# A change to a kernel

A Trainium2 kernel in Tile for eight cores. Each change is traced through the code before it is run; then its result is given, and at the end why.

## The inputs

From the reference program:

~~~python
D_MODEL = 1024
BATCH = 1
SEQ = 256
DEPTH = 1
DEC_BATCH = 1
DEC_SEQ = 512
PAST_LEN = 128
HEAD_DIM = 64
N_HEADS_A = D_MODEL // (2 * HEAD_DIM)
N_HEADS_B = D_MODEL // (2 * HEAD_DIM)
N_KV_B = 2
GQA_GROUP = N_HEADS_B // N_KV_B
WIDTH_A = N_HEADS_A * HEAD_DIM
WIDTH_B = N_HEADS_B * HEAD_DIM
MIX_WIDTH = WIDTH_A + WIDTH_B
KV_WIDTH_B = N_KV_B * HEAD_DIM
IN_COLS = 3 * WIDTH_A + WIDTH_B + 2 * KV_WIDTH_B
DILATED_BRANCHES = ((128, 1), (512, 4), (2048, 16))
WINDOW_B = 128
BLOCK_B = 128
ROPE_THETA = 500000.0
ROPE_DIM = HEAD_DIM // 4
D_FF = 4 * D_MODEL
EPS = 1e-6
NEG_BIG = -1e30
kernel_name = "hymba_dilated_swa_encoder"
_drawn_inputs = setup_float32
def setup_float32(seed: int = 0) -> dict:
    key = jax.random.key(0)
    ks = jax.random.split(key, 16)
    f32 = jnp.float32
    def gain(k, n):
        return 1.0 + 0.01 * jax.random.normal(k, (DEPTH, n), f32)
    return {
        "x_prompt": jax.random.normal(ks[0], (BATCH, SEQ, D_MODEL), f32),
        "x_sample": jax.random.normal(ks[1], (DEC_BATCH, DEC_SEQ, D_MODEL), f32),
        "norm_attn": gain(ks[2], D_MODEL),
        "w_in": jax.random.normal(ks[3], (DEPTH, D_MODEL, IN_COLS), f32) * D_MODEL ** -0.5,
        "q_norm_a": gain(ks[4], HEAD_DIM),
        "k_norm_a": gain(ks[5], HEAD_DIM),
        "q_norm_b": gain(ks[6], HEAD_DIM),
        "k_norm_b": gain(ks[7], HEAD_DIM),
        "sink_b": 0.5 * jax.random.normal(ks[8], (DEPTH, N_HEADS_B), f32),
        "out_norm_a": gain(ks[9], WIDTH_A),
        "out_norm_b": gain(ks[10], WIDTH_B),
        "w_o": jax.random.normal(ks[11], (DEPTH, MIX_WIDTH, D_MODEL), f32) * MIX_WIDTH ** -0.5,
        "norm_mlp": gain(ks[12], D_MODEL),
        "w_up": jax.random.normal(ks[13], (DEPTH, D_MODEL, D_FF), f32) * D_MODEL ** -0.5,
        "w_down": jax.random.normal(ks[14], (DEPTH, D_FF, D_MODEL), f32) * D_FF ** -0.5,
    }
def setup_float32(seed=0):
    import zlib
    import numpy as np
    out = dict(_drawn_inputs(seed))
    spreads = {}
    factors = {'norm_attn': 4.259,
     'q_norm_a': 8.0,
     'k_norm_a': 8.0,
     'q_norm_b': 8.0,
     'k_norm_b': 8.0,
     'sink_b': 8.0,
     'out_norm_a': 8.0,
     'out_norm_b': 8.0,
     'norm_mlp': 7.547}
    for name, (base, spread) in spreads.items():
        noise = np.random.default_rng([zlib.crc32(name.encode()), seed]).standard_normal(out[name].shape)
        drawn = base * np.exp(spread * noise) if base else spread * noise
        out[name] = __import__('jax').numpy.asarray(drawn.astype(out[name].dtype))
    for name, factor in factors.items():
        out[name] = (out[name] * factor).astype(out[name].dtype)
    return out
def setup_inputs():
    return {k: jnp.asarray(v).astype(jnp.bfloat16) for k, v in setup_float32(0).items()}
~~~

## The kernel

This version passes the check below.

~~~python
import numpy as np
from concourse import bass, mybir
from concourse.replica_groups import get_cc_xor_peer_info
F32, F16, BF16, I32 = mybir.dt.float32, mybir.dt.float16, mybir.dt.bfloat16, mybir.dt.uint32
ACTF = mybir.ActivationFunctionType
ALU = mybir.AluOpType
AX = mybir.AxisListType
ENG = mybir.EngineType
EPS = 1e-6
NEG = -30000.0
ARMS = 128
def input_shard_spec():
    return {
        "w_o": (None, None, "hbm"),
        "w_up": (None, None, "hbm"),
        "w_down": (None, None, "hbm"),
    }
def _tables():
    r = np.arange(128)[:, None]
    c = np.arange(128)[None, :]
    ma = np.zeros((128, 7, 128), np.float32)
    for p in range(7):
        d = np.abs(128 * (3 - p) + r - c)
        n = (d <= 64).astype(int) + ((d % 4 == 0) & (d <= 256)) + (d % 16 == 0)
        ma[:, p] = np.where(n > 0, np.log(np.maximum(n, 1)), NEG)
    mb = np.zeros((128, 3, 128), np.float32)
    for p in range(3):
        d = np.abs(128 * (1 - p) + r - c)
        mb[:, p] = np.where(d <= 128, 0.0, NEG)
    ident = np.eye(128, dtype=np.float32)
    consts = np.concatenate([ident, ma.reshape(128, -1), mb.reshape(128, -1)], axis=1).astype(np.float16)
    inv = 500000.0 ** (-np.arange(8, dtype=np.float32) * 2.0 / 16)
    ang = np.arange(512, dtype=np.float32)[:, None] * inv[None, :].astype(np.float32)
    cos = np.concatenate([np.cos(ang), np.cos(ang)], axis=1)
    sin = np.concatenate([np.sin(ang), -np.sin(ang)], axis=1)
    cs = np.stack([cos, sin], axis=1).reshape(4, 128, 2, 16).transpose(1, 0, 2, 3)
    return consts, np.ascontiguousarray(cs.reshape(128, 128), dtype=np.float32)
def kernel(tc, ins, outs):
    nc = tc.nc
    V, S, P, G, Y = nc.vector, nc.scalar, nc.tensor, nc.gpsimd, nc.sync
    ds = bass.ds
    consts_np, cs_np = _tables()
    consts_d = nc.inline_tensor(consts_np, name="consts16")
    cs_d = nc.inline_tensor(cs_np, name="ropetab")
    pid = Y.partition_id()
    par = Y.snap(pid % 2)
    grp = Y.snap(pid // 2)
    kvg = Y.snap(pid // 4)
    groups = [list(range(8))]
    def peer(arm, x):
        return get_cc_xor_peer_info(arm.logical, x, node_id_4=arm.node_id_4)
    def incs(arm, r, q):
        i = get_cc_xor_peer_info(arm.logical - r + q, r ^ q, node_id_4=arm.node_id_4)
        return bin(i.peer_dma_mask).count("1")
    def send(cc, p, dst, src, sem):
        cc.remote_dma(dst, src, remote_sem=sem, pid=p.peer_pid, routing_id=p.peer_routing_id, dma_engine_mask=p.peer_dma_mask)
    with tc.sbuf_pool(name="sb", bufs=1) as sb, tc.sbuf_pool(name="wk", bufs=3) as wk, tc.manual_schedule(), \
            tc.psum_pool(name="psY", bufs=1) as psY:
        def T(shape, dt, name):
            return sb.tile(shape, dt, name=name)
        xs = T([128, 6, 1024], BF16, "xs")
        xT = T([128, 8, 768], BF16, "xT")
        I16 = T([128, 128], F16, "I16")
        ibf = T([128, 128], BF16, "ibf")
        zz = T([128, 512], BF16, "zz")
        one1 = T([1, 128], BF16, "one1")
        rows = T([8, 128], BF16, "rows")
        rows2 = T([16, 128], BF16, "rows2")
        gat = T([128, 8], BF16, "gat")
        cols = T([128, 16], F32, "cols")
        vec = T([1, 4, 64], BF16, "vec")
        snk = T([128, 1], BF16, "snk")
        nsnk = T([128, 1], F32, "nsnk")
        wraw = T([128, 8, 6, 64], BF16, "wraw")
        win = T([128, 8, 384], F16, "win")
        msk = T([128, 1280], F16, "msk")
        MA, MB = msk[:, 0:896], msk[:, 896:1280]
        csab = T([128, 4, 2, 16], F32, "csab")
        rt = T([128, 4, 4, 2, 16], F32, "rt")
        gb = T([128, 4, 64], F32, "gb")
        gcol = T([128, 1], F32, "gcol")
        gk = T([128, 1], F32, "gk")
        qT = T([128, 2, 768], F16, "qT")
        kT = T([128, 768], F16, "kT")
        va = T([128, 6, 2, 64], F16, "va")
        smB = [T([128, 385], F32, "smB%d" % i) for i in range(3)]
        wo = T([128, 8, 512], BF16, "wo")
        wup = T([128, 8, 2048], BF16, "wup")
        wdn = T([128, 32, 512], BF16, "wdn")
        mixd = T([128, 768], F16, "mixd")
        mrp = T([128, 8, 64], F16, "mrp")
        mrs = T([128, 8, 128], F16, "mrs")
        xrp = T([128, 4, 64], BF16, "xrp")
        xrs = T([128, 4, 128], BF16, "xrs")
        x1p_o = T([128, 4, 64], BF16, "x1p_o")
        x1s_o = T([128, 4, 128], BF16, "x1s_o")
        x1p_r = T([128, 4, 64], BF16, "x1p_r")
        x1s_r = T([128, 4, 128], BF16, "x1s_r")
        xgp = T([128, 8, 64], BF16, "xgp")
        xgs = T([128, 8, 128], BF16, "xgs")
        x1sq = T([128, 192], BF16, "x1sq")
        u2 = [T([128, 16, 64], BF16, "u2_p"), T([128, 16, 128], BF16, "u2_s")]
        u2r = [T([128, 16, 64], BF16, "u2r_p"), T([128, 16, 128], BF16, "u2r_s")]
        outp = T([64, 512], BF16, "outp")
        outs_ = T([128, 512], BF16, "outs_")
        blkd = T([128, 128], BF16, "blkd")
        dum = T([128, 1], F32, "dum")
        epsc = T([128, 1], F32, "epsc")
        onesb = T([128, 128], BF16, "onesb")
        msqp = T([128, 8, 64], BF16, "msqp")
        msqs = T([128, 8, 128], BF16, "msqs")
        mxp = T([128, 8, 64], F16, "mxp")
        mxs = T([128, 8, 128], F16, "mxs")
        rsp = T([128, 64], F16, "rsp")
        mgp = T([128, 8, 64], F16, "mgp")
        mgs = T([128, 8, 128], F16, "mgs")
        rss = T([128, 128], F16, "rss")
        ybA = psY.tile([128, 512], F32, name="ybA")
        xp = ins["x_prompt"][0].rearrange("(a p) d -> p a d", p=128)
        xsm = ins["x_sample"][0].rearrange("(a p) d -> p a d", p=128)
        wi = ins["w_in"][0].rearrange("(k p) c -> p k c", p=128)
        V.memset(zz[:], 0.0)
        V.memset(dum[:], 1.0)
        V.memset(epsc[:], EPS)
        V.memset(one1[:], 1.0)
        S.dma_start(out=xs[:, 0], in_=xp[:, 0])
        S.dma_start(out=I16[:], in_=consts_d[:, 0:128])
        S.dma_start(out=rows[:], in_=ins["norm_attn"][0].rearrange("(k p) -> k p", p=128))
        for kh in range(2):
            ks = slice(4 * kh, 4 * kh + 4)
            if kh == 0:
                for b in range(4):
                    Y.dma_start(out=wraw[:, :, b], in_=wi[:, :, ds(pid * 64 + 512 * b, 64)])
                for b in range(2):
                    Y.dma_start(out=wraw[:, :, 4 + b], in_=wi[:, :, ds(kvg * 64 + 2048 + 128 * b, 64)])
        Y.dma_start(out=xs[:, 1], in_=xp[:, 1])
        Y.dma_start(out=xs[:, 2], in_=xsm[:, 0])
        Y.dma_start(out=csab[:], in_=cs_d[:, :].rearrange("p (a b c) -> p a b c", a=4, b=2))
        Y.dma_start(out=xs[:, 3], in_=xsm[:, 1])
        Y.dma_start(out=xs[:, 4:6], in_=xsm[:, 2:4])
        Y.dma_start(out=msk[:], in_=consts_d[:, 128:1408])
        Y.dma_start(out=snk[:], in_=ins["sink_b"][:, ds(pid, 1)].broadcast_to([128, 1]))
        Y.dma_start(out=rows2[0:4], in_=ins["norm_mlp"][0, ds(par * 512, 512)].rearrange("(k p) -> k p", p=128))
        Y.dma_start(out=rows2[4:8], in_=ins["norm_mlp"][0, ds(512 - par * 512, 512)].rearrange("(k p) -> k p", p=128))
        Y.dma_start(out=rows2[8:16, 0:64], in_=ins["out_norm_a"][0].rearrange("(k p) -> k p", p=64))
        Y.dma_start(out=rows2[8:16, 64:128], in_=ins["out_norm_b"][0].rearrange("(k p) -> k p", p=64))
        for i, n in enumerate(["q_norm_a", "q_norm_b", "k_norm_a", "k_norm_b"]):
            G.dma_start(out=vec[:, i], in_=ins[n][:, :])
        wov = ins["w_o"][0].rearrange("(h k p) c -> h p k c", h=2, p=64)
        Y.dma_start(out=wo[0:64], in_=wov[0])
        Y.dma_start(out=wo[64:128], in_=wov[1])
        def load_up(q):
            r0 = (par * 512 if q < 4 else 512 - par * 512) + 128 * (q % 4)
            G.memset(wup[0:1, q, 0:1], 0.0)
            Y.dma_start(out=wup[:, q], in_=ins["w_up"][0, ds(r0, 128), :])
        def load_dn(q):
            G.memset(wdn[0:1, 4 * q, 0:1], 0.0)
            r0 = (par * 2048 if q < 4 else 2048 - par * 2048) + 512 * (q % 4)
            Y.dma_start(out=wdn[:, 4 * q:4 * q + 4], in_=ins["w_down"][0, ds(r0, 512), :].rearrange("(k p) c -> p k c", p=128))
        S.preload_act_table_set("natural_log_exp_and_others")
        S.activation(dum[:], dum[:], ACTF.Exp)
        G.memset(qT[:], 0.0)
        G.memset(blkd[:], 0.0)
        G.memset(blkd[0:64, 0:64], 1.0)
        G.memset(blkd[64:128, 64:128], 1.0)
        G.memset(onesb[:], 1.0)
        psA_cm = tc.psum_pool(name="psA", bufs=2)
        ps = psA_cm.__enter__()
        def warm(n):
            for _ in range(n):
                P.matmul(ybA[:], zz[:, 0:128], zz[:], start=True, stop=True)
        V.tensor_copy(ibf[:], I16[:])
        sst = {}
        hts = {}
        def stL(t):
            tp = ps.tile([128, 8, 128], BF16, name="tp", tag="tp")
            for k in range(8):
                P.transpose(tp[:, k], xs[:, t, 128 * k:128 * k + 128], ibf[:])
            V.tensor_copy(xT[:, :, 128 * t:128 * t + 128], tp[:])
        def stSq(t):
            jx = wk.tile([128, 1024], BF16, name="jx", bufs=2)
            ms = wk.tile([128, 1], F32, name="ms", bufs=4)
            ln = wk.tile([128, 5], F32, name="ln", bufs=4)
            ex = wk.tile([128, 1], F32, name="ex", bufs=4)
            S.activation(jx[:], xs[:, t], ACTF.Square, accum_out=ms[:])
            G.tensor_scalar(ex[:], ms[:], EPS / 1024, EPS * EPS, ALU.mult, ALU.add)
            S.activation(ln[:, 4:5], ms[:], ACTF.Ln, bias=epsc[:], scale=1.0 / 1024)
            sst[t] = {"ln": ln, "ex": ex}
        def stM1(t, groups=((0, 384),)):
            h = ps.tile([128, 512], F32, name="h", tag="hs", bufs=3)
            for c0, c1 in groups:
                for k in range(8):
                    P.matmul(h[:, c0:c1], xT[:, k, 128 * t:128 * t + 128], win[:, k, c0:c1], start=k == 0, stop=k == 7)
            hts[t] = h
        def stH(t):
            h4 = hts[t][:, 0:384].rearrange("p (a b d) -> p a b d", a=2, b=3)
            hsq = wk.tile([128, 2, 2, 64], F32, name="hsq", bufs=2)
            S.activation(hsq[:], h4[:, :, 0:2], ACTF.Square)
            sst[t].update(h4=h4, hsq=hsq)
        def stRd(t):
            sq4 = wk.tile([128, 4], F32, name="sq4")
            V.tensor_reduce(sq4[:], sst[t]["hsq"][:].rearrange("p a b d -> p (a b) d"), AX.X, ALU.add)
            sst[t]["sq4"] = sq4
        def stLE(t):
            d = sst[t]
            rs = wk.tile([128, 5], F32, name="rs")
            S.activation(d["ln"][:, 0:4], d["sq4"][:], ACTF.Ln, bias=d["ex"][:], scale=1.0 / 64)
            S.activation(rs[:], d["ln"][:], ACTF.Exp, scale=-0.5)
            d["rs"] = rs
        def stHr(t):
            d = sst[t]
            pt = t if t < 2 else t - 2
            hr = wk.tile([128, 2, 2, 64], F16, name="hr")
            rs4 = d["rs"][:, 0:4].rearrange("p (a b) -> p a b", a=2).unsqueeze(3).broadcast_to([128, 2, 2, 64])
            V.tensor_tensor(hr[:].rearrange("p b h d -> p h b d"), d["h4"][:, :, 0:2], rs4, ALU.mult)
            S.activation(va[:, t], d["h4"][:, :, 2], ACTF.Copy, scale=d["rs"][:, 4:5])
            hv = hr[:].rearrange("p b h d -> p (b h) d")
            pr = wk.tile([128, 4, 2, 16], F32, name="pr", bufs=2)
            G.tensor_tensor(pr[:], hv[:, :, 0:16].unsqueeze(2).broadcast_to([128, 4, 2, 16]), rt[:, pt], ALU.mult)
            G.tensor_tensor(hv[:, :, 0:8], pr[:, :, 0, 0:8], pr[:, :, 1, 8:16], ALU.add)
            G.tensor_tensor(hv[:, :, 8:16], pr[:, :, 0, 8:16], pr[:, :, 1, 0:8], ALU.add)
            d["hr"] = hr
        def stT(t):
            qk = ps.tile([128, 2, 128], F16, name="qk", tag="o", bufs=2)
            for b in range(2):
                P.transpose(qk[:, b], sst[t]["hr"][:, b].rearrange("p h d -> p (h d)"), I16[:])
            sst[t]["qk"] = qk
        def stG(t):
            qk = sst[t]["qk"]
            sl = slice(128 * t, 128 * t + 128)
            V.tensor_scalar(qT[0:64, 0, sl], qk[0:64, 0], gcol[0:64], None, ALU.mult)
            V.tensor_scalar(qT[64:128, 1, sl], qk[64:128, 0], gcol[64:128], None, ALU.mult)
            V.tensor_copy(kT[:, sl], qk[:, 1])
        units = [(0, hb, i) for i in range(2) for hb in range(2)] + [(1, hb, i) for i in range(4) for hb in range(2)]
        ust = {}
        def geo(u):
            seq, hb, i = units[u]
            t0, n = (0, 2) if seq == 0 else (2, 4)
            js = list(range(n)) if hb == 0 else [j for j in range(n) if abs(i - j) <= 1]
            return seq, hb, i, t0, js, 128 * len(js)
        def stS(u):
            seq, hb, i, t0, js, w = geo(u)
            s = ps.tile([128, 512], F32, name="s", tag="hs", bufs=3)
            qs = slice(128 * (t0 + i), 128 * (t0 + i) + 128)
            P.matmul(s[:, 0:w], qT[:, hb, qs], kT[:, 128 * (t0 + js[0]):128 * (t0 + js[-1]) + 128], start=True, stop=True)
            ust[u] = {"s": s}
        def stR(u):
            seq, hb, i, t0, js, w = geo(u)
            s = ust[u]["s"]
            mk, mid = (MA, 3) if hb == 0 else (MB, 1)
            p0 = mid - i + js[0]
            nm = wk.tile([128, 1], F32, name="nm", bufs=4)
            if hb == 0:
                sm = wk.tile([128, 512], F32, name="sm", bufs=2)
                V.tensor_tensor_reduce(sm[:, 0:w], s[:, 0:w], mk[:, 128 * p0:128 * p0 + w], -1.0, 60000.0, ALU.add, ALU.min, nm[:])
                ust[u].update(nm=nm, sm=sm[:, 0:w], lo=1)
            else:
                sm = smB[(u // 2) % 3]
                V.tensor_tensor_reduce(sm[:, 1:1 + w], s[:, 0:w], mk[:, 128 * p0:128 * p0 + w], -1.0, nsnk[:], ALU.add, ALU.min, nm[:])
                ust[u].update(nm=nm, sm=sm[:, 0:1 + w], lo=0)
        def stE(u):
            seq, hb, i, t0, js, w = geo(u)
            l = wk.tile([128, 1], F32, name="l", bufs=4)
            pe = wk.tile([128, 514], F16, name="pe")
            S.activation(pe[:, ust[u]["lo"]:1 + w], ust[u]["sm"], ACTF.Exp, bias=ust[u]["nm"][:], scale=-1.0, accum_out=l[:])
            ust[u].update(l=l, pe=pe)
        def stN(u):
            rl = wk.tile([128, 1], F32, name="rl", bufs=4)
            V.reciprocal(rl[:], ust[u]["l"][:])
            ust[u]["rl"] = rl
        def stX(u):
            seq, hb, i, t0, js, w = geo(u)
            pT = ps.tile([128, 512], F16, name="pT", tag="tp")
            pe = ust[u]["pe"]
            for x in range(len(js)):
                P.transpose(pT[:, 128 * x:128 * x + 128], pe[:, 1 + 128 * x:129 + 128 * x], I16[:])
            ust[u]["pT"] = pT
        def stC(u):
            seq, hb, i, t0, js, w = geo(u)
            pts = wk.tile([128, 512], F16, name="pts")
            V.tensor_copy(pts[:, 0:w], ust[u]["pT"][:, 0:w])
            ust[u]["pts"] = pts
        def stP(u):
            seq, hb, i, t0, js, w = geo(u)
            pts = ust[u]["pts"]
            if hb == 0:
                ust[u]["o"] = ps.tile([128, 2, 64], F32, name="o", tag="o", bufs=2)
                ust[u]["om"] = wk.tile([128, 2, 64], F16, name="om", bufs=2)
            else:
                ust[u]["o"], ust[u]["om"] = ust[u - 1]["o"], ust[u - 1]["om"]
            o = ust[u]["o"]
            for x, j in enumerate(js):
                P.matmul(
                    o[:, hb], pts[:, 128 * x:128 * x + 128], va[:, t0 + j, hb],
                    start=x == 0, stop=x == len(js) - 1,
                )
        def stO(u):
            seq, hb, i, t0, js, w = geo(u)
            S.activation(ust[u]["om"][:, hb], ust[u]["o"][:, hb], ACTF.Copy, scale=ust[u]["rl"][:])
        def stMT(u):
            seq, hb, i, t0, js, w = geo(u)
            mt = ps.tile([128, 128], F16, name="mt", tag="o", bufs=2)
            P.transpose(mt[:], ust[u]["om"][:].rearrange("p a b -> p (a b)"), I16[:])
            S.copy(mixd[:, 128 * (t0 + i):128 * (t0 + i) + 128], mt[:])
        def send_prompt():
            for arm in tc.SwitchCoreId([ENG.Pool], n=ARMS):
                r = arm.logical % 8
                for d in range(8):
                    q = (r + d) % 8
                    send(cc, peer(arm, r ^ q), mrp[:, r], mixd[:, 64 * (q // 2):64 * (q // 2) + 64], sems[0])
        def send_sample(i):
            for arm in tc.SwitchCoreId([ENG.Pool], n=ARMS):
                r = arm.logical % 8
                for q in (2 * i, 2 * i + 1):
                    send(cc, peer(arm, r ^ q), mrs[:, r], mixd[:, 256 + 128 * i:384 + 128 * i], sems[1])
        def wait_all(sem, dst):
            for arm in tc.SwitchCoreId([ENG.Pool], n=ARMS):
                r = arm.logical % 8
                cc.wait_inc(sem, sum(incs(arm, r, q) for q in range(8)), acquire=[dst])
        def send_pair(dst, src, sem):
            for arm in tc.SwitchCoreId([ENG.Pool], n=ARMS):
                send(cc, peer(arm, 1), dst, src, sem)
        def norm(n, msq, dst):
            nst = ps.tile([128, 128], F32, name="nst", tag="o", bufs=2)
            for c in range(8):
                P.matmul(nst[:, 0:n], blkd[:], msq[:, c], start=c == 0, stop=c == 7)
            nl = wk.tile([128, 128], F32, name="nl", bufs=2)
            S.activation(nl[:, 0:n], nst[:, 0:n], ACTF.Ln, bias=epsc[:], scale=1.0 / 512)
            S.activation(dst[:], nl[:, 0:n], ACTF.Exp, scale=-0.5)
        def setup0():
            ct = ps.tile([128, 8], BF16, name="ct", tag="o", bufs=2)
            P.transpose(ct[:], rows[:], ibf[0:8, 0:8])
            V.tensor_copy(gat[:], ct[:])
        def setup0b():
            pv = ps.tile([128, 512], F32, name="pv", tag="o", bufs=2)
            P.matmul(pv[:, 0:256], one1[:], vec[:].rearrange("p a b -> p (a b)"), start=True, stop=True)
            P.matmul(pv[:, 256:257], vec[:, 0:2].rearrange("p a b -> p (a b)"), one1[:, 0:1], start=True, stop=True)
            P.matmul(pv[:, 257:258], vec[:, 2:4].rearrange("p a b -> p (a b)"), one1[:, 0:1], start=True, stop=True)
            S.copy(gb[:].rearrange("p a b -> p (a b)"), pv[:, 0:256])
            S.copy(gk[:], pv[:, 257:258])
            V.tensor_scalar(gcol[:], pv[:, 256:257], gk[:], 0.125, ALU.mult, ALU.mult)
            for h in range(2):
                V.memset(gcol[64 * h:64 * h + 16], 0.125)
        def setup_rt(i):
            G.tensor_tensor(
                rt[:, i], gb[:, :, 0:16].unsqueeze(2).broadcast_to([128, 4, 2, 16]),
                csab[:, i].unsqueeze(1).broadcast_to([128, 4, 2, 16]), ALU.mult,
            )
        def setup1():
            ct = ps.tile([128, 16], BF16, name="ct2", tag="o", bufs=2)
            P.transpose(ct[:], rows2[:], ibf[0:16, 0:16])
            V.tensor_copy(cols[:], ct[:])
            V.tensor_scalar(nsnk[:], snk[:], -1.0, None, ALU.mult)
            for b in range(3):
                V.tensor_scalar(smB[b][:, 0:1], snk[:], -1.0, None, ALU.mult)
        warm(6)
        setup0()
        def scale_win(b):
            V.tensor_tensor(
                win[:, :, 64 * b:64 * b + 64], wraw[:, :, b], gat[:].unsqueeze(2).broadcast_to([128, 8, 64]), ALU.mult
            )
        stSq(0)
        scale_win(0)
        stL(0)
        for b in range(1, 6):
            scale_win(b)
        warm(11)
        setup0b()
        setup_rt(0)
        setup_rt(1)
        warm(2)
        stM1(0, ((0, 320), (320, 384)))
        stL(1)
        upq = {1: [0], 2: [1, 2], 3: [3], 4: [4], 5: [5, 6], 6: [7]}
        NU = len(units)
        for k in range(1, 6):
            if k >= 3:
                stG(k - 3)
            stH(k - 1)
            stRd(k - 1)
            if k + 1 < 6:
                stL(k + 1)
            stSq(k)
            stLE(k - 1)
            stHr(k - 1)
            if k == 1:
                setup_rt(2)
                setup_rt(3)
            for q in upq.get(k, []):
                load_up(q)
            stM1(k)
            if k >= 2:
                stT(k - 2)
            if k == 4:
                setup1()
            if k == 5:
                stS(0)
                stS(1)
        cc_cm = tc.collective(
            replica_groups=groups, shared_outs=[mrp[:], mrs[:], x1p_r[:], x1s_r[:], u2r[0][:], u2r[1][:], xs[:]], sems=13
        )
        cc = cc_cm.__enter__()
        sems = cc.sems
        NZ = 3
        plan = {9: 0, 11: 1, 13: 2, 14: 3}
        gml = cols[:, 0:8]
        gmlp = gml[:, 0:4].unsqueeze(2).broadcast_to([128, 4, 64])
        zp = []
        stH(5)
        stR(0)
        stRd(5)
        stE(0)
        stG(3)
        stLE(5)
        stHr(5)
        load_up(7)
        stT(4)
        stX(0)
        stR(1)
        stC(0)
        stN(0)
        stE(1)
        stS(2)
        stP(0)
        stG(4)
        stX(1)
        stO(0)
        stR(2)
        stC(1)
        stN(1)
        stE(2)
        stS(3)
        stT(5)
        stP(1)
        stG(5)
        stO(1)
        Y.dma_start(out=xrp[:], in_=xT[:, ds(par * 4, 4), ds(grp * 64, 64)])
        Y.dma_start(out=xrs[:], in_=xT[:, ds(par * 4, 4), ds(grp * 128 + 256, 128)])
        stR(3)
        stS(4)
        for u in range(3, NU + 3):
            if u - 1 < NU:
                stX(u - 1)
            if u + 2 < NU:
                stS(u + 2)
            if u >= 4 and u - 2 < NU:
                stP(u - 2)
            if u < NU:
                stE(u)
            if u + 1 < NU:
                stR(u + 1)
            if u - 1 < NU:
                stC(u - 1)
                stN(u - 1)
            if u >= 4 and u - 2 < NU:
                stO(u - 2)
            if u >= 4 and u % 2 == 0:
                stMT(u - 3)
                if u == 6:
                    send_prompt()
                if u >= 8:
                    send_sample((u - 8) // 2)
            elif u == 3:
                pass
            if u in plan:
                load_dn(plan[u])
            if u == 8:
                wait_all(sems[0], mrp[:])
                G.tensor_tensor(mgp[:], mrp[:], cols[:, 8:16].unsqueeze(2).broadcast_to([128, 8, 64]), ALU.mult)
            if u == 10:
                V.tensor_tensor(msqp[:], mrp[:], mrp[:], ALU.mult)
            if u == 11:
                norm(64, msqp, rsp)
            if u == 12:
                V.tensor_tensor(mxp[:], mgp[:], rsp[:].unsqueeze(1).broadcast_to([128, 8, 64]), ALU.mult)
        ybB = ps.tile([128, 512], F32, name="ybB", tag="o", bufs=2)
        yp = ybB[:, 256:512].rearrange("p (m t) -> p m t", m=4)
        ysh = [ybA[:, 0:256].rearrange("p (m t) -> p m t", m=2), ybB[:, 0:256].rearrange("p (m t) -> p m t", m=2)]
        P.matmul(ybB[:, 256:512], ibf[:], xrp[:].rearrange("p m t -> p (m t)"), start=True, stop=False)
        for m in range(4):
            for c in range(8):
                P.matmul(yp[:, m], wo[:, c, 128 * m:128 * m + 128], mxp[:, c], start=False, stop=m == 3 and c == 7)
        V.tensor_copy(x1p_o[:], yp)
        V.tensor_tensor(xgp[:, 0:4], x1p_o[:], gmlp, ALU.mult)
        wait_all(sems[1], mrs[:])
        S.activation(msqs[:, 4:8], mrs[:, 4:8], ACTF.Square)
        V.tensor_tensor(msqs[:, 0:4], mrs[:, 0:4], mrs[:, 0:4], ALU.mult)
        for c in range(8):
            V.tensor_scalar(mgs[:, c], mrs[:, c], cols[:, 8 + c:9 + c], None, ALU.mult)
        send_pair(x1p_r[:], x1p_o[:], sems[2])
        xrsf = xrs[:].rearrange("p m t -> p (m t)")
        P.matmul(ybA[:, 0:256], ibf[:], xrsf[:, 0:256], start=True, stop=False)
        P.matmul(ybB[:, 0:256], ibf[:], xrsf[:, 256:512], start=True, stop=False)
        norm(128, msqs, rss)
        for h in range(2):
            zp.append(ps.tile([128, 512], F32, name="zp", tag="hs", bufs=3))
            P.matmul(zp[h][:], zz[:, 0:128], zz[:], start=True, stop=False)
        def up_p(h, half, m0=0, m1=8):
            for mm in range(m0, m1):
                m = 8 * h + mm
                for k in range(4 * half, 4 * half + 4):
                    P.matmul(
                        zp[h][:, 64 * mm:64 * mm + 64], wup[:, k, 128 * m:128 * m + 128], xgp[:, k],
                        start=False, stop=half == 1 and mm == 7 and k == 7,
                    )
        up_p(0, 0, 0, 4)
        up_p(0, 0, 4, 8)
        up_p(1, 0)
        load_dn(4)
        load_dn(5)
        cc.wait_inc(sems[2], 16, acquire=[x1p_r[:]])
        V.tensor_tensor(xgp[:, 4:8], x1p_r[:], gml[:, 4:8].unsqueeze(2).broadcast_to([128, 4, 64]), ALU.mult)
        up_p(0, 1)
        for c2 in range(4):
            c0 = 2 * c2
            V.tensor_tensor(mxs[:, c0:c0 + 2], mgs[:, c0:c0 + 2], rss[:].unsqueeze(1).broadcast_to([128, 2, 128]), ALU.mult)
            for c in (c0, c0 + 1):
                for m in range(4):
                    last = m % 2 == 1 and c == 7
                    P.matmul(ysh[m // 2][:, m % 2], wo[:, c, 128 * m:128 * m + 128], mxs[:, c], start=False, stop=last)
        up_p(1, 1)
        for h in range(2):
            q = 1 - h
            S.copy(x1s_o[:, 2 * h:2 * h + 2], ysh[h])
            V.tensor_tensor(
                xgs[:, 2 * q:2 * q + 2], ysh[q], gml[:, 2 * q:2 * q + 2].unsqueeze(2).broadcast_to([128, 2, 128]), ALU.mult
            )
        send_pair(x1s_r[:], x1s_o[:], sems[3])
        cc.wait_inc(sems[3], 16, acquire=[x1s_r[:]])
        zs = {}
        ztags = [("tp", 2), ("tp", 2), ("hs", 3), ("hs", 3), ("hs", 3)]
        zn = [0]
        def ztile():
            tag, nb = ztags[zn[0] % 5]
            zn[0] += 1
            return ps.tile([128, 128], F32, name="z", tag=tag, bufs=nb)
        def up_half(m, half):
            if half == 0:
                zs[m] = ztile()
            for k in range(4 * half, 4 * half + 4):
                P.matmul(zs[m][:], wup[:, k, 128 * m:128 * m + 128], xgs[:, k], start=k == 0, stop=k == 7)
        for m in range(NZ):
            up_half(m, 0)
        for k in range(4):
            V.tensor_scalar(xgs[:, 4 + k], x1s_r[:, k], gml[:, 4 + k:5 + k], None, ALU.mult)
        for h in range(2):
            rl = wk.tile([128, 512], F32, name="relp", bufs=2)
            S.activation(rl[:], zp[h][:], ACTF.Relu)
            V.tensor_tensor(u2[0][:, 8 * h:8 * h + 8].rearrange("p m t -> p (m t)"), zp[h][:], rl[:], ALU.mult)
        load_dn(6)
        load_dn(7)
        sqp = [T([128, 4, 64], F32, "sqp%d" % i) for i in range(2)]
        sqs = [T([128, 4, 128], F32, "sqs%d" % i) for i in range(2)]
        sqjobs = []
        for sq, own, oth in ((sqp, x1p_o, x1p_r), (sqs, x1s_o, x1s_r)):
            sqjobs += [
                (sq[0][:], own[:], own[:], ALU.mult),
                (sq[1][:], oth[:], oth[:], ALU.mult),
                (sq[0][:], sq[0][:], sq[1][:], ALU.add),
                (sq[1][:, 0:2], sq[0][:, 0:2], sq[0][:, 2:4], ALU.add),
                (x1sq[:, 0:64] if sq is sqp else x1sq[:, 64:192], sq[1][:, 0], sq[1][:, 1], ALU.add),
            ]
        send_pair(u2r[0][:], u2[0][:], sems[12])
        for m in range(16):
            if m >= NZ:
                up_half(m, 0)
            up_half(m, 1)
            rl = wk.tile([128, 128], F32, name="rel")
            S.activation(rl[:], zs[m][:], ACTF.Relu)
            V.tensor_tensor(u2[1][:, m], zs[m][:], rl[:], ALU.mult)
            if 1 <= m <= 10:
                G.tensor_tensor(*sqjobs[m - 1])
            if m % 4 == 3:
                c = m // 4
                send_pair(u2r[1][:, 4 * c:4 * c + 4], u2[1][:, 4 * c:4 * c + 4], sems[4 + c])
        cc.wait_inc(sems[12], 16, acquire=[u2r[0][:]])
        for c in range(4):
            cc.wait_inc(sems[4 + c], 16, acquire=[u2r[1][:, 4 * c:4 * c + 4]])
        ss2 = ps.tile([128, 512], F32, name="ss2", tag="o", bufs=2)
        r2a = T([128, 192], F32, "r2a")
        r2 = T([128, 192], F32, "r2")
        yd = {}
        def dn(m, part, ks):
            if (m, part) not in yd:
                yd[m, part] = ztile()[:, 0:128 if part else 64]
            for k in ks:
                src = u2[part][:, k] if k < 16 else u2r[part][:, k - 16]
                P.matmul(yd[m, part], wdn[:, k, 128 * m:128 * m + 128], src, start=k == 0, stop=k == 31)
        op = outs[0][0].rearrange("(t p) (a c) -> p t a c", p=128, a=2)
        os = outs[1][0].rearrange("(t p) (a c) -> p t a c", p=128, a=2)
        fv = xs[:].rearrange("p t (a c) -> p t a c", a=2)
        def fin_a(m, part):
            n = 128 if part else 64
            t1 = wk.tile([128, 128], F32, name="t1")
            ob = wk.tile([128, 128], BF16, name="ob")
            V.tensor_tensor(t1[:, 0:n], yd[m, part], r2[:, 64:192] if part else r2[:, 0:64], ALU.mult)
            V.tensor_tensor(ob[:, 0:n], t1[:, 0:n], x1s_o[:, m] if part else x1p_o[:, m], ALU.add)
            return ob
        def fin_b(m, part, ob):
            n = 128 if part else 64
            tr = ps.tile([128, 128], BF16, name="tr", tag="o", bufs=2)
            P.transpose(tr[0:n], ob[:, 0:n], ibf[:])
            (S.copy if m % 2 else V.tensor_copy)((outs_ if part else outp)[:, 128 * m:128 * m + 128], tr[0:n])
        def fin_send(h, part):
            fs = slice(256 * h, 256 * h + 256)
            sem = sems[8 + 2 * part + h]
            for arm in tc.SwitchCoreId([ENG.Pool], n=ARMS):
                r = arm.logical % 8
                c0 = 512 * (r % 2) + 256 * h
                g = r // 2
                if part:
                    send(cc, peer(arm, r), xs[:, 2 + g, c0:c0 + 256], outs_[:, fs], sem)
                else:
                    send(cc, peer(arm, r), xs[64 * (g % 2):64 * (g % 2) + 64, g // 2, c0:c0 + 256], outp[:, fs], sem)
                if r == 0:
                    cc.wait_inc(sem, sum(incs(arm, 0, q) for q in range(8)), acquire=[xs[:]])
            for a in range(2):
                e = S if a and h == 1 and not part else Y
                if part:
                    e.dma_start(out=os[:, :, a, fs], in_=fv[:, 2:6, a, fs])
                else:
                    e.dma_start(out=op[:, :, a, fs], in_=fv[:, 0:2, a, fs])
        lo, hi = range(0, 16), range(16, 32)
        dn(0, 1, lo)
        dn(1, 1, lo)
        dn(0, 1, range(16, 24))
        P.matmul(ss2[:, 0:192], onesb[:], x1sq[:], start=True, stop=True)
        S.activation(r2a[:], ss2[:, 0:192], ACTF.Ln, bias=epsc[:], scale=1.0 / 1024)
        S.activation(r2[:], r2a[:], ACTF.Exp, scale=-1.0)
        dn(0, 1, range(24, 32))
        dn(1, 1, hi)
        seq = [(m, 1) for m in range(4)] + [(m, 0) for m in range(4)]
        ob0 = fin_a(0, 1)
        ob1 = fin_a(1, 1)
        pend = [((0, 1), ob0), ((1, 1), ob1)]
        for m, part in seq[2:]:
            nk = 20 if part else 26
            dn(m, part, range(0, nk))
            for (pm, pp), ob in pend:
                fin_b(pm, pp, ob)
                if pm % 2:
                    fin_send(pm // 2, pp)
            dn(m, part, range(nk, 32))
            pend = [((m, part), fin_a(m, part))]
        for (pm, pp), ob in pend:
            fin_b(pm, pp, ob)
            fin_send(pm // 2, pp)
        cc_cm.__exit__(None, None, None)
        psA_cm.__exit__(None, None, None)
~~~

## The check

Each version is built for the chip and then run in the instruction-level simulator with its race detector on. The run must end, and the outputs must be finite and agree with the reference within bounds. A version can fail by a data race, a semaphore race, a deadlock, NaN or inf, wrong values, a read of memory that it has not written, or a refusal by the build. The simulator fills memory that was never written with NaN and refuses most reads of bytes that still belong to an earlier tile. Tile gives a tile its slot at its first write; tiles of one tag take their slots in the order in which the code first writes them, while other ready work may be reordered; a deadlock over slots is found when the kernel is built. The race detector takes semaphore waits and drains, with what follows from them, as order. Queue order serves between TensorE's matmuls and transposes, except in the row-tile case below; on another engine it does not order a compute instruction's write after an earlier compute instruction's read, whatever the distance. It also counts as data races, when nothing orders them, two engines on one PSUM bank and 32-partition quadrant, reads included; two matmuls from different row tiles of one tiling mode into one bank and quadrant; and two Pool instructions in which different Q7 cores both read or both write the same 16 partitions, the cores being counted from each operand's start partition. A wait on an engine's compute instruction covers its earlier compute instructions. Most reads of SBUF or PSUM bytes last written under another tensor's name are refused, padding included.

## Change 1, to the kernel above

~~~diff
--- before.py
+++ after.py
@@ -98,7 +98,10 @@
         x1s_r = T([128, 4, 128], BF16, "x1s_r")
         xgp = T([128, 8, 64], BF16, "xgp")
         xgs = T([128, 8, 128], BF16, "xgs")
-        x1sq = T([128, 192], BF16, "x1sq")
+        x1q = T([128, 2, 4, 192], BF16, "x1q")
+        x1h = T([128, 4, 192], BF16, "x1h")
+        gat_p = [T([128, 2, 2, 256], BF16, "gat_p%d" % i) for i in range(2)]
+        gat_s = [T([128, 4, 2, 256], BF16, "gat_s%d" % i) for i in range(2)]
         u2 = [T([128, 16, 64], BF16, "u2_p"), T([128, 16, 128], BF16, "u2_s")]
         u2r = [T([128, 16, 64], BF16, "u2r_p"), T([128, 16, 128], BF16, "u2r_s")]
         outp = T([64, 512], BF16, "outp")
@@ -153,10 +156,11 @@
             r0 = (par * 512 if q < 4 else 512 - par * 512) + 128 * (q % 4)
             G.memset(wup[0:1, q, 0:1], 0.0)
             Y.dma_start(out=wup[:, q], in_=ins["w_up"][0, ds(r0, 128), :])
-        def load_dn(q):
-            G.memset(wdn[0:1, 4 * q, 0:1], 0.0)
-            r0 = (par * 2048 if q < 4 else 2048 - par * 2048) + 512 * (q % 4)
-            Y.dma_start(out=wdn[:, 4 * q:4 * q + 4], in_=ins["w_down"][0, ds(r0, 512), :].rearrange("(k p) c -> p k c", p=128))
+        def load_dn(*qs):
+            for q in qs:
+                G.memset(wdn[0:1, 2 * q, 0:1], 0.0)
+                r0 = (par * 2048 if q < 8 else 2048 - par * 2048) + 256 * (q % 8)
+                Y.dma_start(out=wdn[:, 2 * q:2 * q + 2], in_=ins["w_down"][0, ds(r0, 256), :].rearrange("(k p) c -> p k c", p=128))
         S.preload_act_table_set("natural_log_exp_and_others")
         S.activation(dum[:], dum[:], ACTF.Exp)
         G.memset(qT[:], 0.0)
@@ -178,7 +182,7 @@
                 P.transpose(tp[:, k], xs[:, t, 128 * k:128 * k + 128], ibf[:])
             V.tensor_copy(xT[:, :, 128 * t:128 * t + 128], tp[:])
         def stSq(t):
-            jx = wk.tile([128, 1024], BF16, name="jx", bufs=2)
+            jx = wk.tile([128, 1024], BF16, name="jx", bufs=1)
             ms = wk.tile([128, 1], F32, name="ms", bufs=4)
             ln = wk.tile([128, 5], F32, name="ln", bufs=4)
             ex = wk.tile([128, 1], F32, name="ex", bufs=4)
@@ -365,11 +369,11 @@
         for b in range(1, 6):
             scale_win(b)
         warm(11)
+        stM1(0, ((0, 320), (320, 384)))
         setup0b()
         setup_rt(0)
         setup_rt(1)
-        warm(2)
-        stM1(0, ((0, 320), (320, 384)))
+        stSq(1)
         stL(1)
         upq = {1: [0], 2: [1, 2], 3: [3], 4: [4], 5: [5, 6], 6: [7]}
         NU = len(units)
@@ -380,7 +384,8 @@
             stRd(k - 1)
             if k + 1 < 6:
                 stL(k + 1)
-            stSq(k)
+            if k + 1 < 6:
+                stSq(k + 1)
             stLE(k - 1)
             stHr(k - 1)
             if k == 1:
@@ -388,56 +393,62 @@
                 setup_rt(3)
             for q in upq.get(k, []):
                 load_up(q)
+            if k == 5:
+                stT(3)
+                stS(0)
             stM1(k)
-            if k >= 2:
+            if 2 <= k < 5:
                 stT(k - 2)
             if k == 4:
                 setup1()
-            if k == 5:
-                stS(0)
-                stS(1)
         cc_cm = tc.collective(
-            replica_groups=groups, shared_outs=[mrp[:], mrs[:], x1p_r[:], x1s_r[:], u2r[0][:], u2r[1][:], xs[:]], sems=13
+            replica_groups=groups, shared_outs=[mrp[:], mrs[:], x1p_r[:], x1s_r[:], u2r[0][:], u2r[1][:], *[g[:] for g in gat_p + gat_s]], sems=13
         )
         cc = cc_cm.__enter__()
         sems = cc.sems
         NZ = 3
-        plan = {9: 0, 11: 1, 13: 2, 14: 3}
+        plan = {6: 0, 8: 1, 10: 2, 12: 3}
         gml = cols[:, 0:8]
         gmlp = gml[:, 0:4].unsqueeze(2).broadcast_to([128, 4, 64])
         zp = []
+        stG(3)
+        stR(0)
         stH(5)
-        stR(0)
+        stE(0)
         stRd(5)
-        stE(0)
-        stG(3)
+        stS(1)
+        stR(1)
         stLE(5)
+        stT(4)
+        stE(1)
+        stG(4)
+        stX(0)
         stHr(5)
         load_up(7)
-        stT(4)
-        stX(0)
-        stR(1)
         stC(0)
         stN(0)
-        stE(1)
         stS(2)
+        stR(2)
+        stX(1)
         stP(0)
-        stG(4)
-        stX(1)
-        stO(0)
-        stR(2)
         stC(1)
         stN(1)
         stE(2)
-        stS(3)
+        stO(0)
         stT(5)
-        stP(1)
         stG(5)
-        stO(1)
         Y.dma_start(out=xrp[:], in_=xT[:, ds(par * 4, 4), ds(grp * 64, 64)])
         Y.dma_start(out=xrs[:], in_=xT[:, ds(par * 4, 4), ds(grp * 128 + 256, 128)])
+        stP(1)
+        stS(3)
         stR(3)
+        stO(1)
         stS(4)
+        yp = ybA[:, 256:512].rearrange("p (m t) -> p m t", m=4)
+        def wo_prompt(m0, m1):
+            for m in range(m0, m1):
+                for c in range(8):
+                    P.matmul(yp[:, m], wo[:, c, 128 * m:128 * m + 128], mxp[:, c], start=False, stop=m == 3 and c == 7)
         for u in range(3, NU + 3):
             if u - 1 < NU:
                 stX(u - 1)
@@ -460,38 +471,24 @@
                     send_prompt()
                 if u >= 8:
                     send_sample((u - 8) // 2)
-            elif u == 3:
-                pass
             if u in plan:
                 load_dn(plan[u])
-            if u == 8:
+            if u == 7:
                 wait_all(sems[0], mrp[:])
+                G.tensor_tensor(msqp[:], mrp[:], mrp[:], ALU.mult)
                 G.tensor_tensor(mgp[:], mrp[:], cols[:, 8:16].unsqueeze(2).broadcast_to([128, 8, 64]), ALU.mult)
+            if u == 9:
+                norm(64, msqp, rsp)
             if u == 10:
-                V.tensor_tensor(msqp[:], mrp[:], mrp[:], ALU.mult)
+                G.tensor_tensor(mxp[:], mgp[:], rsp[:].unsqueeze(1).broadcast_to([128, 8, 64]), ALU.mult)
             if u == 11:
-                norm(64, msqp, rsp)
+                P.matmul(ybA[:, 256:512], ibf[:], xrp[:].rearrange("p m t -> p (m t)"), start=True, stop=False)
             if u == 12:
-                V.tensor_tensor(mxp[:], mgp[:], rsp[:].unsqueeze(1).broadcast_to([128, 8, 64]), ALU.mult)
-        ybB = ps.tile([128, 512], F32, name="ybB", tag="o", bufs=2)
-        yp = ybB[:, 256:512].rearrange("p (m t) -> p m t", m=4)
-        ysh = [ybA[:, 0:256].rearrange("p (m t) -> p m t", m=2), ybB[:, 0:256].rearrange("p (m t) -> p m t", m=2)]
-        P.matmul(ybB[:, 256:512], ibf[:], xrp[:].rearrange("p m t -> p (m t)"), start=True, stop=False)
-        for m in range(4):
-            for c in range(8):
-                P.matmul(yp[:, m], wo[:, c, 128 * m:128 * m + 128], mxp[:, c], start=False, stop=m == 3 and c == 7)
-        V.tensor_copy(x1p_o[:], yp)
-        V.tensor_tensor(xgp[:, 0:4], x1p_o[:], gmlp, ALU.mult)
-        wait_all(sems[1], mrs[:])
-        S.activation(msqs[:, 4:8], mrs[:, 4:8], ACTF.Square)
-        V.tensor_tensor(msqs[:, 0:4], mrs[:, 0:4], mrs[:, 0:4], ALU.mult)
-        for c in range(8):
-            V.tensor_scalar(mgs[:, c], mrs[:, c], cols[:, 8 + c:9 + c], None, ALU.mult)
-        send_pair(x1p_r[:], x1p_o[:], sems[2])
-        xrsf = xrs[:].rearrange("p m t -> p (m t)")
-        P.matmul(ybA[:, 0:256], ibf[:], xrsf[:, 0:256], start=True, stop=False)
-        P.matmul(ybB[:, 0:256], ibf[:], xrsf[:, 256:512], start=True, stop=False)
-        norm(128, msqs, rss)
+                wo_prompt(0, 4)
+                V.tensor_copy(x1p_o[:], yp)
+                V.tensor_tensor(xgp[:, 0:4], x1p_o[:], gmlp, ALU.mult)
+                send_pair(x1p_r[:], x1p_o[:], sems[2])
+        load_dn(4, 5)
         for h in range(2):
             zp.append(ps.tile([128, 512], F32, name="zp", tag="hs", bufs=3))
             P.matmul(zp[h][:], zz[:, 0:128], zz[:], start=True, stop=False)
@@ -503,76 +500,91 @@
                         zp[h][:, 64 * mm:64 * mm + 64], wup[:, k, 128 * m:128 * m + 128], xgp[:, k],
                         start=False, stop=half == 1 and mm == 7 and k == 7,
                     )
-        up_p(0, 0, 0, 4)
-        up_p(0, 0, 4, 8)
+        up_p(0, 0)
         up_p(1, 0)
-        load_dn(4)
-        load_dn(5)
+        zb = []
+        def zbank(tag, nb):
+            z = ps.tile([128, 512], F32, name="z", tag=tag, bufs=nb)
+            P.matmul(z[:], zz[:, 0:128], zz[:], start=True, stop=False)
+            zb.append(z)
+        zbank("tp", 2)
+        zbank("tp", 2)
         cc.wait_inc(sems[2], 16, acquire=[x1p_r[:]])
+        load_dn(6, 7)
         V.tensor_tensor(xgp[:, 4:8], x1p_r[:], gml[:, 4:8].unsqueeze(2).broadcast_to([128, 4, 64]), ALU.mult)
+        wait_all(sems[1], mrs[:])
+        load_dn(8, 9, 10, 11)
         up_p(0, 1)
-        for c2 in range(4):
-            c0 = 2 * c2
+        S.activation(msqs[:, 4:8], mrs[:, 4:8], ACTF.Square)
+        V.tensor_tensor(msqs[:, 0:4], mrs[:, 0:4], mrs[:, 0:4], ALU.mult)
+        for c in range(8):
+            V.tensor_scalar(mgs[:, c], mrs[:, c], cols[:, 8 + c:9 + c], None, ALU.mult)
+        norm(128, msqs, rss)
+        zbank("hs", 3)
+        ybB = ps.tile([128, 512], F32, name="ybB", tag="o", bufs=2)
+        ysh = [ybA[:, 0:256].rearrange("p (m t) -> p m t", m=2), ybB[:, 0:256].rearrange("p (m t) -> p m t", m=2)]
+        xrsf = xrs[:].rearrange("p m t -> p (m t)")
+        P.matmul(ybA[:, 0:256], ibf[:], xrsf[:, 0:256], start=True, stop=False)
+        P.matmul(ybB[:, 0:256], ibf[:], xrsf[:, 256:512], start=True, stop=False)
+        for c0 in (0, 2, 4, 6):
             V.tensor_tensor(mxs[:, c0:c0 + 2], mgs[:, c0:c0 + 2], rss[:].unsqueeze(1).broadcast_to([128, 2, 128]), ALU.mult)
-            for c in (c0, c0 + 1):
-                for m in range(4):
-                    last = m % 2 == 1 and c == 7
-                    P.matmul(ysh[m // 2][:, m % 2], wo[:, c, 128 * m:128 * m + 128], mxs[:, c], start=False, stop=last)
+        zbank("o", 2)
+        for c, ms_ in [(c, range(4)) for c in range(6)] + [(6, (0, 1)), (7, (0, 1)), (6, (2, 3)), (7, (2, 3))]:
+            for m in ms_:
+                P.matmul(
+                    ysh[m // 2][:, m % 2], wo[:, c, 128 * m:128 * m + 128], mxs[:, c], start=False, stop=m % 2 == 1 and c == 7
+                )
         up_p(1, 1)
+        S.copy(x1s_o[:, 0:2], ysh[0])
+        V.tensor_tensor(xgs[:, 2:4], ysh[1], gml[:, 2:4].unsqueeze(2).broadcast_to([128, 2, 128]), ALU.mult)
+        S.copy(x1s_o[:, 2:4], ysh[1])
+        V.tensor_tensor(xgs[:, 0:2], ysh[0], gml[:, 0:2].unsqueeze(2).broadcast_to([128, 2, 128]), ALU.mult)
+        send_pair(x1s_r[:], x1s_o[:], sems[3])
+        load_dn(12, 13)
+        cc.wait_inc(sems[3], 16, acquire=[x1s_r[:]])
+        load_dn(14, 15)
+        def up_half(m, ks, last=False):
+            for k in ks:
+                P.matmul(
+                    zb[m // 4][:, 128 * (m % 4):128 * (m % 4) + 128], wup[:, k, 128 * m:128 * m + 128], xgs[:, k],
+                    start=False, stop=last and m % 4 == 3 and k == ks[-1],
+                )
+        for m in range(16):
+            up_half(m, (2, 3, 0, 1))
         for h in range(2):
-            q = 1 - h
-            S.copy(x1s_o[:, 2 * h:2 * h + 2], ysh[h])
-            V.tensor_tensor(
-                xgs[:, 2 * q:2 * q + 2], ysh[q], gml[:, 2 * q:2 * q + 2].unsqueeze(2).broadcast_to([128, 2, 128]), ALU.mult
-            )
-        send_pair(x1s_r[:], x1s_o[:], sems[3])
-        cc.wait_inc(sems[3], 16, acquire=[x1s_r[:]])
-        zs = {}
-        ztags = [("tp", 2), ("tp", 2), ("hs", 3), ("hs", 3), ("hs", 3)]
+            rl = wk.tile([128, 512], F32, name="relp", bufs=2)
+            S.activation(rl[:], zp[h][:], ACTF.Relu)
+            V.tensor_tensor(u2[0][:, 8 * h:8 * h + 8].rearrange("p m t -> p (m t)"), zp[h][:], rl[:], ALU.mult)
+        send_pair(u2r[0][:], u2[0][:], sems[12])
+        for k in range(4):
+            V.tensor_scalar(xgs[:, 4 + k], x1s_r[:, k], gml[:, 4 + k:5 + k], None, ALU.mult)
+        sqj = [
+            lambda: (S.activation(x1q[:, 0, :, 0:64], x1p_o[:], ACTF.Square), S.activation(x1q[:, 1, :, 0:64], x1p_r[:], ACTF.Square)),
+            lambda: S.activation(x1q[:, 0, :, 64:192], x1s_o[:], ACTF.Square),
+            lambda: S.activation(x1q[:, 1, :, 64:192], x1s_r[:], ACTF.Square),
+            lambda: (
+                V.tensor_tensor(x1h[:], x1q[:, 0], x1q[:, 1], ALU.add),
+                V.tensor_tensor(x1h[:, 0:2], x1h[:, 0:2], x1h[:, 2:4], ALU.add),
+            ),
+        ]
+        for c in range(4):
+            for m in range(4 * c, 4 * c + 4):
+                up_half(m, (4, 5, 6, 7), True)
+            for hh in ((0, 512),) if c < 3 else ((0, 256), (256, 512)):
+                rl = wk.tile([128, 512], F32, name="relp", bufs=2)
+                sl = slice(*hh)
+                S.activation(rl[:, sl], zb[c][:, sl], ACTF.Relu)
+                V.tensor_tensor(
+                    u2[1][:, 4 * c:4 * c + 4].rearrange("p m t -> p (m t)")[:, sl], zb[c][:, sl], rl[:, sl], ALU.mult
+                )
+            sqj[c]()
+            send_pair(u2r[1][:, 4 * c:4 * c + 4], u2[1][:, 4 * c:4 * c + 4], sems[4 + c])
+        ztags = [("hs", 3), ("hs", 3), ("hs", 3), ("tp", 2), ("tp", 2)]
         zn = [0]
         def ztile():
             tag, nb = ztags[zn[0] % 5]
             zn[0] += 1
-            return ps.tile([128, 128], F32, name="z", tag=tag, bufs=nb)
-        def up_half(m, half):
-            if half == 0:
-                zs[m] = ztile()
-            for k in range(4 * half, 4 * half + 4):
-                P.matmul(zs[m][:], wup[:, k, 128 * m:128 * m + 128], xgs[:, k], start=k == 0, stop=k == 7)
-        for m in range(NZ):
-            up_half(m, 0)
-        for k in range(4):
-            V.tensor_scalar(xgs[:, 4 + k], x1s_r[:, k], gml[:, 4 + k:5 + k], None, ALU.mult)
-        for h in range(2):
-            rl = wk.tile([128, 512], F32, name="relp", bufs=2)
-            S.activation(rl[:], zp[h][:], ACTF.Relu)
-            V.tensor_tensor(u2[0][:, 8 * h:8 * h + 8].rearrange("p m t -> p (m t)"), zp[h][:], rl[:], ALU.mult)
-        load_dn(6)
-        load_dn(7)
-        sqp = [T([128, 4, 64], F32, "sqp%d" % i) for i in range(2)]
-        sqs = [T([128, 4, 128], F32, "sqs%d" % i) for i in range(2)]
-        sqjobs = []
-        for sq, own, oth in ((sqp, x1p_o, x1p_r), (sqs, x1s_o, x1s_r)):
-            sqjobs += [
-                (sq[0][:], own[:], own[:], ALU.mult),
-                (sq[1][:], oth[:], oth[:], ALU.mult),
-                (sq[0][:], sq[0][:], sq[1][:], ALU.add),
-                (sq[1][:, 0:2], sq[0][:, 0:2], sq[0][:, 2:4], ALU.add),
-                (x1sq[:, 0:64] if sq is sqp else x1sq[:, 64:192], sq[1][:, 0], sq[1][:, 1], ALU.add),
-            ]
-        send_pair(u2r[0][:], u2[0][:], sems[12])
-        for m in range(16):
-            if m >= NZ:
-                up_half(m, 0)
-            up_half(m, 1)
-            rl = wk.tile([128, 128], F32, name="rel")
-            S.activation(rl[:], zs[m][:], ACTF.Relu)
-            V.tensor_tensor(u2[1][:, m], zs[m][:], rl[:], ALU.mult)
-            if 1 <= m <= 10:
-                G.tensor_tensor(*sqjobs[m - 1])
-            if m % 4 == 3:
-                c = m // 4
-                send_pair(u2r[1][:, 4 * c:4 * c + 4], u2[1][:, 4 * c:4 * c + 4], sems[4 + c])
+            return ps.tile([128, 128], F32, name="yd", tag=tag, bufs=nb)
         cc.wait_inc(sems[12], 16, acquire=[u2r[0][:]])
         for c in range(4):
             cc.wait_inc(sems[4 + c], 16, acquire=[u2r[1][:, 4 * c:4 * c + 4]])
@@ -588,7 +600,6 @@
                 P.matmul(yd[m, part], wdn[:, k, 128 * m:128 * m + 128], src, start=k == 0, stop=k == 31)
         op = outs[0][0].rearrange("(t p) (a c) -> p t a c", p=128, a=2)
         os = outs[1][0].rearrange("(t p) (a c) -> p t a c", p=128, a=2)
-        fv = xs[:].rearrange("p t (a c) -> p t a c", a=2)
         def fin_a(m, part):
             n = 128 if part else 64
             t1 = wk.tile([128, 128], F32, name="t1")
@@ -604,38 +615,39 @@
         def fin_send(h, part):
             fs = slice(256 * h, 256 * h + 256)
             sem = sems[8 + 2 * part + h]
+            gt = (gat_s if part else gat_p)[h]
             for arm in tc.SwitchCoreId([ENG.Pool], n=ARMS):
                 r = arm.logical % 8
-                c0 = 512 * (r % 2) + 256 * h
                 g = r // 2
                 if part:
-                    send(cc, peer(arm, r), xs[:, 2 + g, c0:c0 + 256], outs_[:, fs], sem)
+                    send(cc, peer(arm, r), gt[:, g, r % 2], outs_[:, fs], sem)
                 else:
-                    send(cc, peer(arm, r), xs[64 * (g % 2):64 * (g % 2) + 64, g // 2, c0:c0 + 256], outp[:, fs], sem)
+                    send(cc, peer(arm, r), gt[64 * (g % 2):64 * (g % 2) + 64, g // 2, r % 2], outp[:, fs], sem)
                 if r == 0:
-                    cc.wait_inc(sem, sum(incs(arm, 0, q) for q in range(8)), acquire=[xs[:]])
+                    cc.wait_inc(sem, sum(incs(arm, 0, q) for q in range(8)), acquire=[gt[:]])
             for a in range(2):
                 e = S if a and h == 1 and not part else Y
-                if part:
-                    e.dma_start(out=os[:, :, a, fs], in_=fv[:, 2:6, a, fs])
-                else:
-                    e.dma_start(out=op[:, :, a, fs], in_=fv[:, 0:2, a, fs])
+                e.dma_start(out=(os if part else op)[:, :, a, fs], in_=gt[:, :, a])
         lo, hi = range(0, 16), range(16, 32)
-        dn(0, 1, lo)
-        dn(1, 1, lo)
-        dn(0, 1, range(16, 24))
-        P.matmul(ss2[:, 0:192], onesb[:], x1sq[:], start=True, stop=True)
+        dn(0, 1, range(0, 12))
+        dn(1, 1, range(0, 12))
+        dn(0, 1, range(12, 16))
+        dn(1, 1, range(12, 16))
+        for j in range(2):
+            P.matmul(ss2[:, 0:192], onesb[:], x1h[:, j], start=j == 0, stop=j == 1)
+        dn(2, 1, lo)
         S.activation(r2a[:], ss2[:, 0:192], ACTF.Ln, bias=epsc[:], scale=1.0 / 1024)
         S.activation(r2[:], r2a[:], ACTF.Exp, scale=-1.0)
-        dn(0, 1, range(24, 32))
+        dn(0, 1, hi)
         dn(1, 1, hi)
         seq = [(m, 1) for m in range(4)] + [(m, 0) for m in range(4)]
         ob0 = fin_a(0, 1)
         ob1 = fin_a(1, 1)
         pend = [((0, 1), ob0), ((1, 1), ob1)]
         for m, part in seq[2:]:
+            k0 = 16 if (m, part) == (2, 1) else 0
             nk = 20 if part else 26
-            dn(m, part, range(0, nk))
+            dn(m, part, range(k0, nk))
             for (pm, pp), ob in pend:
                 fin_b(pm, pp, ob)
                 if pm % 2:
~~~

### Trace

1. Hunks in order.
- `x1sq` becomes `x1q`, `x1h`; four gather tiles `gat_p`, `gat_s` are new.
- `load_dn` takes several q, 256 rows each.
- `jx` has 1 buffer.
- `stM1(0)` moves before `setup0b`; `stSq` runs a tile earlier; `warm(2)` goes.
- At k=5 `stT(3)`, `stS(0)` precede `stM1(5)`.
- `shared_outs` swaps `xs` for the gather tiles; the prologue is reordered.
- Prompt norm, mixing and w_o move to u=7 to 12, and `yp` moves into `ybA`.
- The up projection of the sample accumulates in four banks `zb`.
- The squares move to ACT and V.
- `ztags` changes; the final gather goes to `gt`; the `dn` order changes.

2. SBUF space, with 32-byte padding per tile.
- `xs` to `nsnk`: 27552. Through `va`: 52192. `smB` 3*1568: 56896. `wo`, `wup`, `wdn`: 130624. `mixd` to `xgs`: 142912.
- New tiles: 3072+1536+4096+8192, giving 159808. `u2`, `u2r`: 172096. `outp` to `rss`: 184320. `r2a`, `r2`: 185856.
- Pool `wk`: `jx` 2048, `ms`/`ln`/`ex` 384, `hsq` 2048, `sq4`/`rs` 192, `hr` 1536, `pr` 1024, `nm`/`l`/`rl` 384, `sm` 4096, `pe` 3*1056=3168, `pts` 3072, `om` 512, `nl` 1024, `relp` 4096, `t1` 1536, `ob` 768. Sum 25888.
- Total 211744. The Trainium skill (SBUF) gives about 208 KiB usable. It fits with about 1,200 bytes over; a second `jx` buffer would not have fitted.

3. `load_dn`. The plan gives q=0..3 at u=6, 8, 10, 12; the later calls give 4,5 / 6,7 / 8..11 / 12,13 / 14,15. Each q fills `wdn[:, 2 * q:2 * q + 2]`. q=7 reads row par*2048+1792, k 14 and 15; q=8 begins the other half at k=16. All 32 k are written once, and the DMA follows its memset by tile dependency.

4. `stSq` one ahead. Calls are 0, 1, then 2..5 from k=1..4. At k, `ln` of k-1, k and k+1 are live, within 4. `jx` has only ACT writers and no reader. Closed.

5. Tag "hs", 3 slots: h0..h4, s0, h5, s1, s2, s3, s4. s0 reuses h2's slot (`stHr(2)`, k=3), h5 takes h3's, s1 takes h4's (`stHr(4)` at k=5), s2 takes s0's after `stR(0)`, s3 takes s1's after `stR(1)`. In the loop `stS(u+2)` needs `stR(u-1)`, one trip earlier. The last is s11 at u=9, so zp0, zp1 and zb[2] find free slots.

6. Tag "o", 2 slots: ct, pv, qk0, qk1, qk2, ct2, qk3, qk4, o0, qk5.
- qk3 needs ct2, read in `setup1`. qk4 needs `stG(2)`, at the start of k=5. o0 needs `stG(3)`, which is now first after the loop. qk5 needs `stG(4)`, written before `stP(0)`.
- u=4: o2 and mt take the slots freed by `stG(5)` and `stO(1)`.
- u=9: `nst` comes after `stO(7)`, so o6 is free.
- At the tail the order is mt11, nst, ybB, zb[3], ss2, tr. zb[3] needs nst read by Ln, and `norm(128, msqs, rss)` precedes it; ss2 needs ybB read by the `x1s_o`/`xgs` instructions. No cycle.

7. Tag "tp" and `ztile`: zb[0], zb[1] follow the last pT, copied by `stC(11)`. The yd order is hs, hs, hs, tp, tp, hs, hs, hs. The sixth, (1,0), needs `fin_a(0, 1)`; the eighth, (3,0), needs `fin_a` of (2,1). Both precede in code. PSUM banks: 2+3+2+1 = 8.

8. Does `ybA` lose partial sums? At u=11 `start=True` opens columns 256:512, and u=12 adds 32 matmuls and reads `yp` to `x1p_o`. The later `P.matmul(ybA[:, 0:256], ... start=True` clears the bank's bits by the zero region that the Trainium skill (PSUM) describes, but the data of `yp` has already been consumed, and Tile orders the write after V's same-bank read. For `ysh`, c=7 is last for each m. The `zb` banks are zeroed with `start=True`, then only added to. These close.

9. Pool operands. `G.tensor_tensor(msqp...)` and those that write `mgp` and `mxp` read `mrp`, `mgp`, `rsp`, `cols`: all SBUF, start partition 0, so each core keeps its partitions. `wait_all(sems[0]...)` at u=7 follows `send_prompt` at u=6, and `mixd` 0:256 is complete after `stMT(1)` and `stMT(3)`.

10. Remote waits. On Pool: sends of sems[2] at u=12, the last sample send at u=14, then the waits on sems[2] and sems[1], then the sems[3] send and wait, then sems[12] and sems[4..7] sent before being waited on. Every core sends before it waits, and each semaphore has one purpose. Closed.

11. Squares. `x1q` is fully written by the four ACT squares (0:64 and 64:192, both halves). `x1h` adds in place with exact overlap, 0:2 plus 2:4. The two ss2 matmuls sum `x1h[:, 0]` and `x1h[:, 1]`: all 8 blocks counted once. dn(2,1) runs lo first, then k0=16 to 20, then 20 to 32: `start` at k=0, `stop` at k=31.

12. Who writes the gather tiles? `send(cc, peer(arm, r), gt[:, g, r % 2], outs_[:, fs], sem)`: core r addresses peer r xor r = 0. For r=0..7 core 0 receives g=0..3 with r%2=0,1, a full tile; the prompt rows 64*(g%2), block g//2 likewise. On core 0 the wait sits in `if r == 0:`, and the output DMAs follow it.

13. And on cores 1 to 7? The loop `for a in range(2):` with `e.dma_start(out=(os if part else op)[:, :, a, fs], in_=gt[:, :, a])` stands outside the arms and outside `if r == 0`, so every core issues it. No memset, DMA or remote write ever puts bytes into `gat_p` or `gat_s` there: the only destination is peer 0. Before the change the source was `fv`, a view of `xs`, which each core had loaded with its inputs, so the same unneeded stores moved written bytes. Now they move never-written SBUF. The first is fin_send(0, 1), reading `gat_s[0]`. Nothing printed makes these DMAs conditional; whether only core 0's outputs are compared does not alter that the read happens.

14. Is some writer overlooked? `shared_outs=[..., *[g[:] for g in gat_p + gat_s]]` only registers the tiles, just as for `mrp`, which gets real remote writes on every core. It is not printed as a fill. The suspicion stands, unless the simulator lets a plain DMA copy carry unwritten bytes to an unneeded output.

15. Weighing. Slots, semaphores, banks, space and arithmetic all close. The remaining fault is certain on every schedule under the stated rule: cores 1 to 7 read gather tiles that nobody wrote there. The forecast is a read of unwritten memory at the first output store. The doubt is whether the check notices a DMA that only copies such bytes on cores whose outputs may not be compared.

Verdict before the run: it reads memory that it has not written, or goes out of bounds (chance of passing: 42 in 100).

### Result

The version read memory that it had not written, or went out of bounds.

~~~text
concourse.bass_interp.WorkerFailure: Worker process crashed during simulation: 3 (exit code 1), 4 (exit code 1), 7 (exit code 1), 8 (exit code 1)
Worker 3 raised RuntimeError: Attempt to read data for sbuf tensor gat_s0_152 (id: 51) accessed memory that's uninitialized
(The other workers' errors are in this exception's `raised`, and on stderr.)
~~~

## Trying a fix

Step 13 found it: the tensor gat_s0_152 is `gat_s[0]`, which fin_send(0, 1) stores on every core although only core 0 receives it. Workers 3, 4, 7 and 8 report the read. A repair must give all four gather tiles local bytes before the collective opens.

~~~diff
--- before.py
+++ after.py
@@ -169,4 +169,6 @@
         G.memset(blkd[64:128, 64:128], 1.0)
         G.memset(onesb[:], 1.0)
+        for g in gat_p + gat_s:
+            G.memset(g[:], 0.0)
         psA_cm = tc.psum_pool(name="psA", bufs=2)
         ps = psA_cm.__enter__()
~~~

Every byte of the four gather tiles is now written on each core, so the stores on cores 1 to 7 carry zeros. The memsets stand before the collective that shares the tiles, where the loads of `xs` stood before the change, so remote writes to core 0 should follow them. No tile, semaphore or SBUF byte is added. The remaining risk is a fault in the reordered tail that the crash hid. Chance of passing: 85 in 100.

The patched version passed the check.

The run confirms that written gather tiles satisfy the check and that no other fault stood behind this one; the patched version was not run on a chip. The patch quiets the check: core 0 delivers the same, and cores 1 to 7 still make idle stores, now of zeros. It costs Pool four memsets. "A repair must give all four gather tiles local bytes" is too strict: storing from core 0 alone would also avoid the read. "Workers 3, 4, 7 and 8 report the read" says more than the message: it prints the read for worker 3 alone, and of workers 4, 7 and 8 only that they crashed.

## Why change 1 failed

The check's own rule decides: most reads of memory never written are refused, a plain DMA copy's among them. The declared count cannot help on cores 1 to 7: the join pads their arms up to the largest total, and no bytes arrive there. Before the change, the same stores read `xs` through `fv`. By the code a chip would store stale SBUF bytes there and leave core 0's result alone, so only the checker objects.

The trace in hindsight. Right outcome by the right cause, found in steps 12 and 13. The message settles the doubt of steps 14 and 15: a plain DMA copy of unwritten bytes is refused.

Step 5 is false in "one trip earlier": `stS(u+2)` reuses the slot of s(u-1), and `stR(u-1)` is issued two trips earlier, or before the loop for u = 3 and 4.

Step 10 is false in "On Pool: ... then the waits on sems[2] and sems[1]": the `cc.wait_inc` calls there only declare a count and themselves hold no engine; later accesses of the acquired buffers wait. No deadlock follows either way.

The space sum, 211744 of about 212,800 bytes, recounts correctly, and the patched version adds nothing to it.

To carry over. When a buffer that every core reads is replaced by a fresh tile filled by remote writes to one core, check who writes it on each of the other cores before their unconditional reads. A padded wait and a place in `shared_outs` write nothing.
